# A change to a kernel

A Trainium2 kernel in Tile for eight cores. Each change is traced through the code before it is run; then its result is given, and at the end why.

## The inputs

From the reference program:

~~~python
D_MODEL = 1024
BATCH = 1
SEQ = 512
DEPTH = 2
HEAD_DIM = 64
GRID_W = 64
NA_HEADS = 4
NA_WIN_ROWS = 8
NA_WIN_COLS = 16
DIL_HEADS = 6
DIL_PATTERNS = ((128, 1), (512, 4), (2048, 16))
DIL_Q_BLOCK = 128
CONV_CH = 384
CONV_WIDTH = 31
ROPE_THETA = 10000.0
NORM_EPS = 1e-6
NEG_INF = -1e30
NA_W = NA_HEADS * HEAD_DIM
DIL_W = DIL_HEADS * HEAD_DIM
D_MIX = NA_W + DIL_W + CONV_CH
D_IN = 4 * NA_W + 4 * DIL_W + 3 * CONV_CH
kernel_name = "hybrid_na_dilated_conformer_block"
_drawn_inputs = setup_float32
def setup_float32(seed: int = 0) -> dict:
    key = jax.random.key(0)
    ks = jax.random.split(key, 13)
    f32 = jnp.float32
    x = jax.random.normal(ks[0], (BATCH, SEQ, D_MODEL), f32)
    norm_g = 1.0 + 0.01 * jax.random.normal(ks[1], (DEPTH, D_MODEL), f32)
    w_in = jax.random.normal(ks[2], (DEPTH, D_MODEL, D_IN), f32) * D_MODEL ** -0.5
    na_rpb = 0.02 * jax.random.normal(ks[3], (DEPTH, NA_HEADS, 2 * NA_WIN_ROWS - 1, 2 * NA_WIN_COLS - 1), f32)
    conv_w = jax.random.normal(ks[4], (DEPTH, CONV_WIDTH, CONV_CH), f32) * CONV_WIDTH ** -0.5
    conv_b = 0.01 * jax.random.normal(ks[5], (DEPTH, CONV_CH), f32)
    conv_ln_g = 1.0 + 0.01 * jax.random.normal(ks[6], (DEPTH, CONV_CH), f32)
    conv_ln_b = 0.01 * jax.random.normal(ks[7], (DEPTH, CONV_CH), f32)
    pw_w = jax.random.normal(ks[8], (DEPTH, CONV_CH, CONV_CH), f32) * CONV_CH ** -0.5
    pw_b = 0.01 * jax.random.normal(ks[9], (DEPTH, CONV_CH), f32)
    w_out = jax.random.normal(ks[10], (DEPTH, D_MIX, D_MODEL), f32) * D_MIX ** -0.5
    final_g = 1.0 + 0.01 * jax.random.normal(ks[11], (D_MODEL,), f32)
    return {"x": x, "norm_g": norm_g, "w_in": w_in, "na_rpb": na_rpb, "conv_w": conv_w,
            "conv_b": conv_b, "conv_ln_g": conv_ln_g, "conv_ln_b": conv_ln_b, "pw_w": pw_w,
            "pw_b": pw_b, "w_out": w_out, "final_g": final_g}
def setup_float32(seed=0):
    import zlib
    import numpy as np
    out = dict(_drawn_inputs(seed))
    spreads = {}
    factors = {'norm_g': 8.0,
     'na_rpb': 8.0,
     'conv_b': 8.0,
     'conv_ln_g': 8.0,
     'conv_ln_b': 8.0,
     'pw_b': 8.0,
     'final_g': 5.652}
    for name, (base, spread) in spreads.items():
        noise = np.random.default_rng([zlib.crc32(name.encode()), seed]).standard_normal(out[name].shape)
        drawn = base * np.exp(spread * noise) if base else spread * noise
        out[name] = __import__('jax').numpy.asarray(drawn.astype(out[name].dtype))
    for name, factor in factors.items():
        out[name] = (out[name] * factor).astype(out[name].dtype)
    return out
def setup_inputs():
    return {k: jnp.asarray(v).astype(jnp.bfloat16) for k, v in setup_float32(0).items()}
~~~

## The kernel

This version passes the check below.

~~~python
import numpy as np
import ml_dtypes
import concourse.bass as bass
from concourse import mybir
BF = mybir.dt.bfloat16
F32 = mybir.dt.float32
F32R = mybir.dt.float32r
HF = mybir.dt.float16
AF = mybir.ActivationFunctionType
ALU = mybir.AluOpType
AX = mybir.AxisListType
G8 = [list(range(8))]
NEG = -1e30
EPS = 1e-6
UNIT = float(np.log(2.0) / 53)
D, S, HD = 1024, 512, 64
TOK = 64
ORDER = ("""
ABa ABb ho QKa thb u2a QKb u2b bsh conv t2 t1 CG cv1:A cv2:A mix thg fp0 cga kf:A cgb qf fp1 Bt0
sendC S2 Bt1 SH S0 waitC qst S3 S1 A3 thsh qsm Z0 qsf A0 GK E3 A1 E0 cb R3 E1 R0 mu T3 ks1 T0 C3:A
Z1 cc A2 csq Z2 thf R1 Z3 E2 ks2 ss T1 vt:A ms R2 Ss pow C0:A V3 As C1:A V0 gs Es V1 T2 dg gsh rb
C2:A Rs res yn Ts yg V2 Cs:A yf tny Vs act sendY ysh pw sendS hb waitY yc out1 waitS yk4 out2 out3
""".split(), """
QKa ABa ho ABb SH thb CG qst u2b thsh u2a QKb thg gsh cgb GK t1 cga t2 mix ks2 conv kf:A ks1 qf thf
gs S0 cv1:A S1 cv2:A A0 S2 qsm Z0 sendC A2 qsf E0 Z1 A1 E2 S3 waitC res cb E1 Ss A3 mu Z2 cc E3 R1
Z3 As T1 csq vt:A R3 ss Es ms R2 T3 pow R0 C3:A T2 Rs T0 C2:A dg V3 C0:V C1:A rb Ts yn V2 Cs:A yg V1
V0 Vs tny yf ysh act sendY sendS pw hb waitY out1 yc waitS yk4 out2 out3
""".split())
TB = (0, 1, 2)
BANK = (
    dict(zab=0, zqk=1, cps=2, zcg=3, qmp=4, fp0=5, fp1=6, S2=0, zsh=1, S0=2, S3=3, S1=4, qsm=5,
         zv=6, zgk=5, mu=3, P3=2, P0=4, ss=3, P1=2, Ss=0, P2=3, rb=6, xo=4, Ps=0, pwp=2),
    dict(zqk=0, zab=1, zsh=2, zcg=3, zgk=4, qmp=5, cps=6, S0=1, S1=2, S2=3, qsm=0, zv=5, S3=4,
         xo=6, Ss=1, mu=0, P1=3, ss=2, P3=4, P2=0, P0=1, rb=5, Ps=2, pwp=4),
)
def input_shard_spec():
    every = ("core_a", "core_b", "hbm")
    return {
        "x": (None, every, None),
        "conv_w": (None, None, every),
    }
def _tables():
    bf = ml_dtypes.bfloat16
    ident = np.eye(128, dtype=np.float32)
    mix = np.zeros((128, 128), np.float32)
    for d in range(64):
        sw = (d + 32) % 64
        mix[d, d] = 1
        mix[64 + sw, d] = 1
        mix[sw, 64 + d] = 1
        mix[64 + d, 64 + d] = 1
    pair = np.zeros((128, 128), np.float32)
    for p in range(128):
        pair[p, p] = 1
        pair[p, (p + 64) % 128] = 1
    idb = np.zeros((128, 48), np.float32)
    for c in range(48):
        idb[c, c] = 1
        idb[64 + c, c] = 1
    flip = np.zeros((128, 128), np.float32)
    for q in range(64):
        flip[q, 63 - q] = 1
        flip[64 + q, 127 - q] = 1
    swap = np.zeros((128, 128), np.float32)
    for p in range(128):
        swap[p, 64 * (p // 64) + (p % 64 + 32) % 64] = 1
    consts = np.concatenate([ident, mix, pair, idb, flip, swap], axis=1).astype(bf)
    inv = 10000.0 ** (-np.arange(32, dtype=np.float64) * 2.0 / 64)
    ang = np.arange(S, dtype=np.float64)[None, :] * inv[:, None]
    rot = np.stack([np.concatenate([np.cos(ang)] * 2, 0),
                    np.concatenate([np.sin(ang), -np.sin(ang)], 0)], 1).astype(np.float32)
    p = np.arange(128)[:, None]
    u = np.arange(1024)[None, :]
    delta = u - p - 448
    m = ((np.abs(delta) <= 64).astype(int)
         + ((np.abs(delta) <= 256) & (delta % 4 == 0)).astype(int)
         + (delta % 16 == 0).astype(int))
    dil = np.array([7.6e31, 0.0, -53.0, -84.0])[m].astype(bf)
    c = np.arange(64)
    cs = np.clip(c - 8, 0, 48)
    j = np.arange(64)
    win = (j[None, :] >= cs[:, None]) & (j[None, :] < cs[:, None] + 16)
    na = np.tile(np.where(win, 0.0, 7.6e31), (2, 16)).astype(bf)
    cmt = np.stack([na] * 4 + [dil] * 4).reshape(1024, 1024)
    bst = np.stack([dil[:, 448 - 128 * (r % 4):960 - 128 * (r % 4)] for r in range(8)]).reshape(1024, S)
    sel = np.zeros((8, 128, 4), np.float32)
    sel[:4] = (0, 1, 0, -1)
    sel[4:] = (1, 0, 0, 0)
    return consts, rot, cmt, bst, sel.reshape(1024, 4)
def kernel(tc, ins, outs):
    nc = tc.nc
    pid = nc.partition_id()
    consts_np, rot_np, cm_np, bst_np, sel_np = _tables()
    consts_d = nc.inline_tensor(consts_np, name="consts_d")
    rot_d = nc.inline_tensor(rot_np, name="rot_d")
    cm_d = nc.inline_tensor(cm_np, name="cm_d")
    bst_d = nc.inline_tensor(bst_np, name="bst_d")
    sel_d = nc.inline_tensor(sel_np, name="sel_d")
    rpbs = nc.dram_tensor("rpbs", [2, 640], BF)
    out = outs[0][0]
    V, A, P_, T = nc.vector, nc.scalar, nc.gpsimd, nc.tensor
    sbp = tc.sbuf_pool(name="sb", bufs=1)
    wkp = tc.sbuf_pool(name="wk", bufs=1)
    psp = tc.psum_pool(name="ps", bufs=1)
    with sbp as sb, wkp as wk, psp as ps, tc.manual_schedule():
        def psum(b, name="pz"):
            return ps.tile([128, S], F32, name=name, tag=f"b{b}", bufs=1)
        x_own = sb.tile([64, D], BF, name="x_own")
        nc.sync.dma_start(x_own[:], ins["x"][0])
        cst = sb.tile([128, 688], BF, name="cst")
        nc.sync.dma_start(cst[:], consts_d[:])
        ident, mix, pair, idb = cst[:, 0:128], cst[:, 128:256], cst[:, 256:384], cst[:, 384:432]
        flip = cst[:, 432:560]
        rts = sb.tile([64, 2, S], F32, name="rts")
        nc.sync.dma_start(rts[:], rot_d[:])
        gT = sb.tile([128, 2, 8], BF, name="gT")
        with nc.allow_non_contiguous_dma(reason="small vectors"):
            nc.sync.dma_start(gT[:], ins["norm_g"].rearrange("l (p m) -> p l m", p=128))
        sel = sb.tile([128, 4], F32, name="sel")
        wd = [sb.tile([31, 48], BF, name=f"wd{l}") for l in range(2)]
        nc.sync.dma_start(wd[0][:], ins["conv_w"][0])
        W = []
        for l in range(2):
            W.append(dict(
                qk=sb.tile([128, 8, 128], BF, name=f"wqk{l}"),
                gk=sb.tile([128, 8, 128], BF, name=f"wgk{l}"),
                v=sb.tile([128, 8, 128], BF, name=f"wv{l}"),
                sh=sb.tile([128, 8, 128], BF, name=f"wsh{l}"),
                ab=sb.tile([128, 8, 112], BF, name=f"wab{l}"),
                cg=sb.tile([128, 8, 64], BF, name=f"wcg{l}"),
                wo=sb.tile([128, 8, D], BF, name=f"wo{l}"),
                pw=sb.tile([128, 3, 384], BF, name=f"wpw{l}"),
            ))
            P_.memset(W[l]["ab"][:, :, 48:64], 0.0)
            P_.memset(W[l]["cg"][:, :, 48:64], 0.0)
        hi = pid // 4
        blk = pid % 4
        def fullcol(jj):
            return bass.ds(pid * 64 + hi * (768 + 128 * jj) + 256 * jj, 64)
        def shcol(jj):
            return bass.ds(hi * 64 + (1024 + 256 + 384 * jj), 64)
        def load(l, *names, eng=nc.sync):
            wi = ins["w_in"][l].rearrange("(p m) c -> p m c", p=128)
            w = W[l]
            wo = ins["w_out"][l]
            for n in names:
                cols = dict(qk=(fullcol(0), fullcol(1)), gk=(fullcol(3), shcol(1)), v=(fullcol(2), shcol(2)),
                            sh=(shcol(0), shcol(3))).get(n)
                if cols:
                    eng.dma_start(w[n][:, :, 0:64], wi[:, :, cols[0]])
                    eng.dma_start(w[n][:, :, 64:128], wi[:, :, cols[1]])
                elif n == "ab":
                    nc.sync.dma_start(w["ab"][:, :, 0:48], wi[:, :, bass.ds(pid * 48 + 2560, 48)])
                    nc.sync.dma_start(w["ab"][:, :, 64:112], wi[:, :, bass.ds(pid * 48 + 2944, 48)])
                elif n == "cg":
                    nc.sync.dma_start(w["cg"][:, :, 0:48], wi[:, :, bass.ds(pid * 48 + 3328, 48)])
                elif n == "pw":
                    nc.sync.dma_start(w["pw"][:], ins["pw_w"][l].rearrange("(p j) n -> p j n", p=128))
                elif n == "wo1":
                    nc.sync.dma_start(w["wo"][:, 4, :], wo[512:640, :])
                    nc.sync.dma_start(w["wo"][:, 5:8, :], wo[640:1024, :].rearrange("(p j) d -> p j d", p=128))
                elif n == "wo2":
                    nc.sync.dma_start(w["wo"][:, 0:4, :], wo[0:512, :].rearrange("(p k) d -> p k d", p=128))
                elif n == "rg":
                    src = rpbs[l:l + 1, :]
                    ap = bass.AP(tensor=src.tensor, offset=src.offset + 80 - 79, ap=[[1, 64], [31, 17], [1, 64]])
                    nc.sync.dma_start(rg[l][:], ap)
                elif n == "prm":
                    with nc.allow_non_contiguous_dma(reason="small vectors"):
                        for i, nm in enumerate(("conv_b", "conv_ln_g", "conv_ln_b", "pw_b")):
                            nc.sync.dma_start(prm_b[:, :, i, :], ins[nm].rearrange("l (p j) -> p l j", p=128))
                elif n == "cm":
                    nc.sync.dma_start(cm[:], cm_d[bass.ds(pid * 128, 128)])
                elif n == "bst":
                    nc.sync.dma_start(bst[:], bst_d[bass.ds(pid * 128, 128)])
                elif n == "fg":
                    for hh in range(2):
                        nc.sync.dma_start(fgb[64 * hh:64 * hh + 64, :],
                                          ins["final_g"][512 * hh:512 * hh + 512].unsqueeze(0).to_broadcast([64, 512]))
                elif n == "sel":
                    nc.sync.dma_start(sel[:], sel_d[bass.ds(pid * 128, 128)])
                elif n == "wd1":
                    nc.sync.dma_start(wd[1][:], ins["conv_w"][1])
                else:
                    raise KeyError(n)
        zpad = sb.tile([2, 2, 80], BF, name="zpad")
        prm_b = sb.tile([128, 2, 4, 3], BF, name="prm_b")
        prm = sb.tile([128, 2, 4, 3], F32, name="prm")
        rt = sb.tile([128, 2, S], F32, name="rt")
        rtq = sb.tile([64, 2, 128], F32, name="rtq")
        cm = sb.tile([128, 1024], BF, name="cm")
        bst = sb.tile([128, S], BF, name="bst")
        bsh = sb.tile([128, S], F32, name="bsh")
        rg = [sb.tile([64, 17, 64], BF, name=f"rg{l}") for l in range(2)]
        Bt = [sb.tile([128, 1024], F32, name=f"Bt{l}") for l in range(2)]
        fgb = sb.tile([128, S], BF, name="fgb")
        gate = sb.tile([1, 8], HF, name="gate")
        gate_d = nc.dram_tensor("gate_d", [1, 8], HF)
        ngate = [0]
        def hold(src):
            g = ngate[0]
            ngate[0] += 1
            P_.tensor_copy(gate[:, g:g + 1], src)
            nc.sync.dma_start(gate_d[:, g:g + 1], gate[:, g:g + 1])
        V.memset(zpad[:], 0.0)
        onesh = sb.tile([128, 128], HF, name="onesh")
        V.memset(onesh[:], 1.0)
        onesw = sb.tile([128, S], HF, name="onesw")
        V.memset(onesw[:], 1.0)
        load(0, "qk")
        load(0, "ab", "sel")
        mhalf = sb.tile([128, 1], F32, name="mhalf")
        V.memset(mhalf[:], -0.5)
        ones = sb.tile([128, 128], BF, name="ones")
        V.memset(ones[:], 1.0)
        onesf = sb.tile([64, 128], F32, name="onesf")
        V.memset(onesf[:], 1.0)
        u2 = [sb.tile([112, 272], HF, name=f"u2{l}") for l in range(2)]
        wqt = [sb.tile([128, 2, 16], BF, name=f"wqt{l}") for l in range(2)]
        Wc = [sb.tile([112, 16, 112], BF, name=f"wc{l}") for l in range(2)]
        for l in range(2):
            V.memset(u2[l][:], 0.0)
            V.memset(wqt[l][:], 0.0)
            V.memset(Wc[l][:, :, 48:64], 0.0)
        def warm_up(n):
            if not n:
                return
            warm = psum(6)
            for i in range(n):
                T.matmul(warm[:], onesh[:], onesw[:], start=True, stop=True)
        warm_up(9)
        xs = wk.tile([64, 4], F32, name="xs")
        xsq = wk.tile([64, D], BF, name="xsq")
        A.activation(xsq[:, 0:512], x_own[:, 0:512], AF.Square, accum_out=xs[:, 0:1])
        V.tensor_tensor_reduce(xsq[:, 512:1024], x_own[:, 512:1024], x_own[:, 512:1024], 1.0, 0.0,
                               ALU.mult, ALU.add, xs[:, 1:2])
        V.tensor_tensor(xs[:, 2:3], xs[:, 0:1], xs[:, 1:2], ALU.add)
        V.tensor_scalar(xs[:, 2:3], xs[:, 2:3], 1.0 / D, EPS, ALU.mult, ALU.add)
        P_.tensor_tensor(xs[:, 3:4], xs[:, 2:3], mhalf[0:64, :], ALU.pow)
        P_.dma_start(bass.AP(tensor=rpbs.tensor if hasattr(rpbs, "tensor") else rpbs, offset=0,
                            ap=[[640, 2], [545, 2], [1, 80]]), zpad[:])
        P_.dma_start(rpbs[:, 80:545],
                    ins["na_rpb"].rearrange("l h a b -> l h (a b)")[:, bass.ds(blk, 1), :]
                    .rearrange("l h n -> l (h n)"))
        gTf = sb.tile([128, 2, 8], F32, name="gTf")
        V.tensor_copy(gTf[:], gT[:])
        identf = sb.tile([64, 64], F32, name="identf")
        V.tensor_copy(identf[:], ident[0:64, 0:64])
        identr = sb.tile([128, 128], F32R, name="identr")
        V.tensor_copy(identr[:], ident)
        identh = sb.tile([128, 128], HF, name="identh")
        A.copy(identh[:], ident)
        mixr = sb.tile([128, 128], F32R, name="mixr")
        A.copy(mixr[:], mix)
        swapr = sb.tile([128, 128], F32R, name="swapr")
        A.copy(swapr[:], cst[:, 560:688])
        dgh = wk.tile([64, 64], BF, name="dgh")
        V.tensor_scalar(dgh[:], ident[0:64, 0:64], xs[:, 3:4], None, ALU.mult)
        dgl = wk.tile([64, 64], BF, name="dgl")
        V.scalar_tensor_tensor(dgl[:], ident[0:64, 0:64], xs[:, 3:4], dgh[:], ALU.mult, ALU.subtract)
        xn = psum("o")[:].rearrange("p (m t) -> p m t", m=8)
        for m in range(8):
            T.matmul(xn[:, m, :], x_own[:, m::8], dgh[:], start=True, stop=False)
            T.matmul(xn[:, m, :], x_own[:, m::8], dgl[:], start=False, stop=True)
        halves = [slice(0, 4), slice(4, 8)]
        def gather_h(l, mine):
            h = sb.tile([128, 8, 8, 64], HF, name=f"h{l}")
            with tc.collective(replica_groups=G8, shared_outs=[h[:]], sems=2) as cc:
                for i, ms_ in enumerate(halves):
                    cc.remote_dma_broadcast_einops(h[:, ms_], mine[:, ms_], remote_sem=cc.sems[i],
                                                   repeat="R p m t -> S p m R t")
                hold(mine[0:1, 4, 0:1])
                for i, ms_ in enumerate(halves):
                    cc.wait_inc(cc.sems[i], 16, acquire=[h[:, ms_]])
            return h
        flips = sb.tile([64, 64], BF, name="flips")
        def build_wc(l):
            wtp = psum(5)
            T.matmul(wtp[0:48, 0:31], wd[l][:], ident[0:31, 0:31], start=True, stop=True)
            wtp = wtp[0:48]
            q = wqt[l]
            V.tensor_scalar(q[0:48, 0, :], wtp[:, 0:31:2], 0.5, None, ALU.mult)
            V.tensor_scalar(q[64:112, 0, 0:15], wtp[:, 1:31:2], 0.5, None, ALU.mult)
            V.tensor_scalar(q[0:48, 1, 1:16], wtp[:, 1:31:2], 0.5, None, ALU.mult)
            V.tensor_scalar(q[64:112, 1, :], wtp[:, 0:31:2], 0.5, None, ALU.mult)
            for p in range(2):
                V.tensor_tensor(Wc[l][:, :, 64 * p:64 * p + 48],
                                               idb[0:112].unsqueeze(1).to_broadcast([112, 16, 48]),
                                               q[0:112, p, :].unsqueeze(2).to_broadcast([112, 16, 48]), ALU.mult)
        def bias_mm(l, hh, b):
            fp = psum(b, "fp")
            for half in range(2):
                r0 = 8 * hh + 1 - half
                T.matmul(fp[64 * half:64 * half + 64, :], flips[:],
                         rg[l][:, r0:r0 + 8, :].rearrange("p a b -> p (a b)"), start=True, stop=True)
            return fp
        def bias_add(l, hh, fp):
            c5 = slice(512 * hh, 512 * hh + 512)
            V.scalar_tensor_tensor(Bt[l][:, c5], cm[:, c5], UNIT, fp[:], ALU.mult, ALU.add)
        def sum_rows(src, b):
            ss = psum(b, "ss")
            for i, a in enumerate(src):
                T.matmul(ss[0:64, 0:1], a, ones[:, 0:1], start=(i == 0), stop=(i == len(src) - 1))
            return ss
        def rstd(ss, scale, ms):
            V.tensor_scalar(ms[:, 0:1], ss[0:64, 0:1], scale, EPS, ALU.mult, ALU.add)
        def rpow(ms):
            P_.tensor_tensor(ms[:, 1:2], ms[:, 0:1], mhalf[0:64, :], ALU.pow)
        def rdiag(ms):
            dg = wk.tile([64, 64], F32, name="dg")
            V.tensor_scalar(dg[:], identf[:], ms[:, 1:2], None, ALU.mult)
            return dg
        def rbcast(dg, b):
            rb = psum(b, "rb")
            T.matmul(rb[:, 0:64], onesf[:], dg[:], start=True, stop=True)
            return rb
        mine0 = wk.tile([128, 8, 64], HF, name="mine0")
        for ms_ in halves:
            V.tensor_tensor(mine0[:, ms_], xn[:, ms_], gTf[:, 0, ms_].unsqueeze(2).to_broadcast([128, 4, 64]), ALU.mult)
        h = gather_h(0, mine0)
        V.tensor_scalar(rt[0:64, 0, :], rts[:, 0, :], sel[0:64, 0:1], sel[0:64, 1:2], ALU.mult, ALU.add)
        A.activation(rt[64:128, 0, :], rts[:, 0, :], AF.Identity, scale=sel[0:64, 0:1], bias=sel[0:64, 1:2])
        V.tensor_scalar(rt[0:64, 1, :], rts[:, 1, :], sel[0:64, 0:1], None, ALU.mult)
        A.activation(rt[64:128, 1, :], rts[:, 1, :], AF.Copy, scale=sel[0:64, 0:1])
        V.tensor_scalar(flips[:], flip[0:64, 0:64], sel[0:64, 3:4], None, ALU.mult)
        warm_up(13)
        build_wc(0)
        load(0, "rg", "cm", "gk", "cg", "v", "sh", "bst", "wd1", "prm", "pw", "wo1", "wo2")
        for l in range(2):
            w = W[l]
            hf = h[:].rearrange("p m r t -> p m (r t)")
            def zmm(z, wt, ms_):
                for m in ms_:
                    T.matmul(z, wt[:, m, :], hf[:, m, :], start=(m == 0), stop=(m == 7))
            t1 = wk.tile([128, S], F32R, name="t1")
            t2 = wk.tile([128, S], F32R, name="t2")
            qf = wk.tile([64, S], F32R, name="qf")
            kf = wk.tile([64, S], F32R, name="kf")
            ho = wk.tile([128, 8, 128], HF, name="ho")
            thb = wk.tile([112, S], F32, name="thb")
            thg = wk.tile([128, 256], F32, name="thg")
            csrc = wk.tile([48, 8, 128], HF, name="csrc")
            crec = wk.tile([128, 3, 128], HF, name="crec")
            cb = wk.tile([128, 3, 64], HF, name="cb")
            ccn = wk.tile([128, 3, 64], F32, name="ccn")
            csq = wk.tile([128, 3, 64], BF, name="csq")
            yn = wk.tile([128, 3, 64], F32, name="yn")
            tny = wk.tile([128, 3, 64], F32, name="tny")
            act = wk.tile([128, 3, 64], HF, name="act")
            hb = wk.tile([128, 3, 64], F32, name="hb")
            yc = wk.tile([128, 3, 64], HF, name="yc")
            lms = wk.tile([64, 2], F32, name="lms")
            ks = wk.tile([128, S], F32R, name="ks")
            qst = wk.tile([128, 128], F32R, name="qst")
            qsf = wk.tile([128, 128], F32R, name="qsf")
            thf = wk.tile([64, S], F32, name="thf")
            gs = wk.tile([64, S], F32, name="gs")
            thsh = wk.tile([128, 128], F32, name="thsh")
            gsh = wk.tile([64, 128], F32, name="gsh")
            vt = wk.tile([128, 4, 128], HF, name="vt")
            yf = wk.tile([64, 8, 64], HF, name="yf")
            yr = wk.tile([128, 4, 64], HF, name="yr")
            ysh = wk.tile([64, 128], HF, name="ysh")
            yshr = wk.tile([64, 8, 128], HF, name="yshr")
            yk4 = wk.tile([128, 64], HF, name="yk4")
            o = psum("o")
            P = {}
            X = {}
            def bk(n):
                if n not in P:
                    P[n] = psum(BANK[l][n], n)
                return P[n]
            def cp(e, out_, in_):
                if e == "A":
                    A.copy(out_, in_)
                else:
                    V.tensor_copy(out_, in_)
            def gated(out_, th, z):
                V.scalar_tensor_tensor(out_, th, 1.0, z, ALU.add, ALU.mult)
            def lnb(i):
                return prm[:, l, i, :].unsqueeze(2).to_broadcast([128, 3, 64])
            def st_Z(t):
                for m in range(8):
                    T.matmul(bk("zv")[:, 128 * t:128 * t + 128], hf[:, m, 128 * t:128 * t + 128], w["v"][:, m, :],
                             start=(m == 0), stop=(m == 7))
            def st_CG():
                for m in range(8):
                    for hh in range(2):
                        T.matmul(bk("zcg")[64 * hh:64 * hh + 64, 0:256], w["cg"][:, m, :],
                                 hf[:, m, 256 * hh:256 * hh + 256], start=(m == 0), stop=(m == 7))
            def st_cg(hh):
                rows = slice(64 * hh, 64 * hh + 48)
                gated(csrc[:, 4 * hh:4 * hh + 4, 64:128], thg[rows, :].rearrange("p (s t) -> p s t", t=64),
                      bk("zcg")[rows, 0:256].rearrange("p (s t) -> p s t", t=64))
            def st_conv():
                for jj in range(16):
                    T.matmul(bk("cps")[0:112, 0:256], Wc[l][:, jj, :], u2[l][:, jj:jj + 256],
                             start=(jj == 0), stop=(jj == 15))
            def st_cv(e, ph):
                cp(e, csrc[:, :, ph:64:2], bk("cps")[64 * ph:64 * ph + 48, 0:256].rearrange("p (s t) -> p s t", t=32))
            def st_SH():
                for m in range(8):
                    T.matmul(bk("zsh")[:, 0:128], w["sh"][:, m, :], ho[:, m, :], start=(m == 0), stop=(m == 7))
            def st_mix():
                T.matmul(bk("qmp")[:], identr[:], t1[:], start=True, stop=False)
                T.matmul(bk("qmp")[:], swapr[:], t2[:], start=False, stop=True)
            def st_qst():
                V.tensor_tensor(qst[0:64, :], bk("zsh")[0:64, 0:128], rtq[:, 0, :], ALU.mult)
                V.tensor_tensor(qst[64:128, :], bk("zsh")[0:64, 0:128], rtq[:, 1, :], ALU.mult)
            def q_of(u):
                return qsf[:] if u == "s" else qf[:, 128 * int(u):128 * int(u) + 128]
            def st_S(u):
                T.matmul(bk("S" + u)[:], q_of(u), ks[:] if u == "s" else kf[:], start=True, stop=True)
            def st_A(u):
                bias = bsh[:] if u == "s" else Bt[l][:, 448 - 128 * int(u):960 - 128 * int(u)]
                X["sc" + u] = wk.tile([128, S], F32, name="sc", bufs=3)
                X["st" + u] = wk.tile([128, 4], F32, name="st", bufs=6)
                V.tensor_tensor_reduce(X["sc" + u][:], bk("S" + u)[:], bias, 1.0, 3e38, ALU.add, ALU.min,
                                       X["st" + u][:, 1:2])
            def st_E(u):
                st = X["st" + u]
                X["pr" + u] = wk.tile([128, S], HF, name="pr", bufs=5)
                A.activation(X["pr" + u][:], X["sc" + u][:], AF.Exp, bias=st[:, 1:2], scale=-1.0, accum_out=st[:, 2:3])
            def st_R(u):
                st = X["st" + u]
                V.reciprocal(st[:, 3:4], st[:, 2:3])
                X["dg" + u] = wk.tile([128, 128], HF, name="dgn", bufs=5)
                V.tensor_scalar(X["dg" + u][:], identh[:], st[:, 3:4], 0.5, ALU.mult, ALU.mult)
            def st_T(u):
                for t in range(4):
                    T.matmul(bk("P" + u)[:, 128 * t:128 * t + 128], X["pr" + u][:, 128 * t:128 * t + 128],
                             X["dg" + u][:], start=True, stop=True)
            def st_C(e, u):
                X["pT" + u] = wk.tile([128, S], HF, name="pT", bufs=5)
                cp(e, X["pT" + u][:], bk("P" + u)[:])
            def st_V(u):
                v0 = 64 if u == "s" else 0
                oT = o[64:128, 0:128] if u == "s" else o[0:64, 128 * int(u):128 * int(u) + 128]
                for t in range(4):
                    T.matmul(oT, vt[:, t, v0:v0 + 64], X["pT" + u][:, 128 * t:128 * t + 128],
                             start=(t == 0), stop=(t == 3))
            def st_sendC():
                X["cc"] = cc = tc.collective(replica_groups=G8, shared_outs=[crec[:]], sems=1)
                X["c"] = cc = cc.__enter__()
                cc.remote_dma_broadcast_einops(
                    crec[:], csrc[:],
                    remote_sem=cc.sems[0], rearrange="R (i j) S f -> S (R i) j f", sizes={"i": 16, "j": 3})
                if l == 0:
                    hold(csrc[0:1, 0, 0:1])
                    load(1, "rg", "qk", "ab", "gk")
                    P_.tensor_copy(prm[:], prm_b[:])
            def st_waitC():
                X["c"].wait_inc(X["c"].sems[0], 16, acquire=[crec[:]])
                X["cc"].__exit__(None, None, None)
            def st_sendY():
                X["cc"] = cc = tc.collective(replica_groups=G8, shared_outs=[yr[:], yshr[:]], sems=2)
                X["c"] = cc = cc.__enter__()
                cc.remote_dma_broadcast_einops(
                    yr[:], yf[:],
                    remote_sem=cc.sems[0], rearrange="R (i k) S t -> S (R i) k t", sizes={"i": 16, "k": 4})
            def st_sendS():
                cc = X["c"]
                cc.remote_dma_broadcast_einops(yshr[:], ysh[:], remote_sem=cc.sems[1], repeat="R p t -> S p R t")
                if l == 0:
                    hold(ysh[0:1, 0:1])
                    load(1, "cg", "v", "sh")
            def st_waitY():
                X["c"].wait_inc(X["c"].sems[0], 16, acquire=[yr[:]])
            def st_waitS():
                X["c"].wait_inc(X["c"].sems[1], 16, acquire=[yshr[:]])
                X["cc"].__exit__(None, None, None)
            def st_yk4():
                yfl = yshr[:].rearrange("p r t -> p (r t)")
                P_.tensor_copy(yk4[0:64, :], yfl[:, bass.ds(pid * 64, 64)])
                P_.tensor_copy(yk4[64:128, :], yfl[:, bass.ds(pid * 64 + 512, 64)])
            def st_mu():
                for jj in range(3):
                    T.matmul(bk("mu")[:, 0:64], onesh[:], cb[:, jj, :], start=(jj == 0), stop=(jj == 2))
            def st_pw():
                for jo in range(3):
                    for jj in range(3):
                        T.matmul(bk("pwp")[:, 64 * jo:64 * jo + 64], w["pw"][:, jj, jo::3], act[:, jj, :],
                                 start=(jj == 0), stop=(jj == 2))
            def st_yg():
                for jj in range(3):
                    V.tensor_scalar(yn[:, jj, :], yn[:, jj, :], prm[:, l, 1, jj:jj + 1], prm[:, l, 2, jj:jj + 1],
                                    ALU.mult, ALU.add)
            def st_hb():
                for jj in range(3):
                    V.tensor_scalar(hb[:, jj, :], bk("pwp")[:, 64 * jj:64 * jj + 64], 0.5, prm[:, l, 3, jj:jj + 1],
                                    ALU.mult, ALU.add)
            def st_res():
                xo = bk("xo")
                if l == 0:
                    for m in range(8):
                        T.matmul(xo[:, 64 * m:64 * m + 64], x_own[:, m::8], ident[0:64, 0:64], start=m == 0,
                                 stop=False, skip_group_check=True)
                else:
                    for hh in range(2):
                        rows = slice(64 * hh, 64 * hh + 64)
                        first = True
                        for xx in (xhi, xlo):
                            for m in range(8):
                                T.matmul(xo[rows, m::8], xx[:, m, :], ident[:, rows], start=first, stop=False,
                                         skip_group_check=True)
                                first = False
            def st_bsh():
                P_.tensor_copy(rtq[:], rts[:, :, bass.ds(blk * 128, 128)])
                P_.tensor_scalar(bsh[:], bst[:], UNIT, None, ALU.mult)
            def yt(k):
                return yr[:, k, :] if k < 4 else yk4[:] if k == 4 else yc[:, k - 5, :]
            def st_out(ks_):
                xo = bk("xo")
                if l == 0:
                    for m in range(8):
                        for k in ks_:
                            T.matmul(xo[:, 64 * m:64 * m + 64], w["wo"][:, k, m::8], yt(k), start=False,
                                     stop=k == 7, skip_group_check=True)
                else:
                    for k in ks_:
                        for hh in range(2):
                            rows = slice(64 * hh, 64 * hh + 64)
                            T.matmul(xo[rows, :], yt(k), w["wo"][:, k, 512 * hh:512 * hh + 512], start=False,
                                     stop=(k == 7), skip_group_check=True)
            steps = dict(
                QKa=lambda: zmm(bk("zqk")[:], w["qk"], range(4)), QKb=lambda: zmm(bk("zqk")[:], w["qk"], range(4, 8)),
                ABa=lambda: zmm(bk("zab")[0:112], w["ab"], range(4)),
                ABb=lambda: zmm(bk("zab")[0:112], w["ab"], range(4, 8)),
                GK=lambda: zmm(bk("zgk")[:], w["gk"], range(8)), CG=st_CG, SH=st_SH, mix=st_mix, conv=st_conv,
                t1=lambda: V.tensor_tensor(t1[:], bk("zqk")[:], rt[:, 0, :], ALU.mult),
                t2=lambda: V.tensor_tensor(t2[:], bk("zqk")[:], rt[:, 1, :], ALU.mult),
                ho=lambda: P_.tensor_copy(ho[:], hf[:, :, bass.ds(blk * 128, 128)]),
                qf=lambda: A.activation(qf[:], bk("qmp")[0:64, :], AF.Copy, scale=-0.125),
                kf=lambda e: cp(e, kf[:], bk("qmp")[64:128, :]),
                thb=lambda: A.activation(thb[64:112, :], bk("zab")[64:112, :], AF.Tanh, scale=0.5),
                u2a=lambda: gated(u2[l][0:48, 8:264], thb[64:112, 1::2], bk("zab")[0:48, 1::2]),
                u2b=lambda: gated(u2[l][64:112, 7:263], thb[64:112, 0::2], bk("zab")[0:48, 0::2]),
                thg=lambda: A.activation(thg[:], bk("zcg")[:, 0:256], AF.Tanh, scale=0.5),
                cga=lambda: st_cg(0), cgb=lambda: st_cg(1),
                cv1=lambda e: st_cv(e, 0), cv2=lambda e: st_cv(e, 1),
                qst=st_qst,
                qsm=lambda: T.matmul(bk("qsm")[:, 0:128], mixr[:], qst[:], start=True, stop=True),
                qsf=lambda: A.activation(qsf[:], bk("qsm")[:, 0:128], AF.Copy, scale=-0.125),
                thsh=lambda: A.activation(thsh[64:128, :], bk("zsh")[64:128, 0:128], AF.Tanh, scale=0.5),
                gsh=lambda: gated(gsh[:], thsh[64:128, :], bk("zsh")[64:128, 0:128]),
                ks1=lambda: V.tensor_tensor(ks[0:64, :], bk("zgk")[64:128, :], rts[:, 0, :], ALU.mult),
                ks2=lambda: V.tensor_tensor(ks[64:128, :], bk("zgk")[64:128, :], rts[:, 1, :], ALU.mult),
                thf=lambda: A.activation(thf[:], bk("zgk")[0:64, :], AF.Tanh, scale=0.5),
                gs=lambda: gated(gs[:], thf[:], bk("zgk")[0:64, :]),
                vt=lambda e: cp(e, vt[:].rearrange("p t c -> p (t c)"), bk("zv")[:]),
                sendC=st_sendC, waitC=st_waitC, sendY=st_sendY, sendS=st_sendS, waitY=st_waitY, waitS=st_waitS,
                yk4=st_yk4, res=st_res, bsh=st_bsh,
                cb=lambda: V.tensor_tensor(cb[:], crec[:, :, 0:64], lnb(0), ALU.add),
                mu=st_mu,
                cc=lambda: V.scalar_tensor_tensor(ccn[:], bk("mu")[:, 0:64].unsqueeze(1).to_broadcast([128, 3, 64]),
                                                  -1.0 / 384, cb[:], ALU.mult, ALU.add),
                csq=lambda: A.activation(csq[:], ccn[:], AF.Square),
                ss=lambda: P.update(ss=sum_rows([csq[:, jj, :] for jj in range(3)], BANK[l]["ss"])),
                ms=lambda: rstd(P["ss"], 1.0 / 384, lms), pow=lambda: rpow(lms),
                dg=lambda: X.update(dg=rdiag(lms)),
                rb=lambda: P.update(rb=rbcast(X["dg"], BANK[l]["rb"])),
                yn=lambda: V.tensor_tensor(yn[:], ccn[:], P["rb"][:, 0:64].unsqueeze(1).to_broadcast([128, 3, 64]),
                                           ALU.mult),
                yg=st_yg,
                tny=lambda: A.activation(tny[:], yn[:], AF.Tanh, scale=0.5),
                act=lambda: gated(act[:], tny[:], yn[:]), pw=st_pw, hb=st_hb,
                yc=lambda: V.scalar_tensor_tensor(yc[:], hb[:], 0.5, crec[:, :, 64:128], ALU.mult, ALU.mult),
                yf=lambda: V.tensor_tensor(yf[:].rearrange("p s t -> p (s t)"), o[0:64, :], gs[:], ALU.mult),
                ysh=lambda: V.tensor_tensor(ysh[:], o[64:128, 0:128], gsh[:], ALU.mult),
                out1=lambda: st_out(range(4)), out2=lambda: st_out((4,)), out3=lambda: st_out((5, 6, 7)),
            )
            for hh in range(2):
                steps[f"fp{hh}"] = lambda hh=hh: P.update({f"fp{hh}": bias_mm(l, hh, BANK[l][f"fp{hh}"])})
                steps[f"Bt{hh}"] = lambda hh=hh: bias_add(l, hh, P[f"fp{hh}"])
            for t in range(4):
                steps[f"Z{t}"] = lambda t=t: st_Z(t)
            for u in "0123s":
                for f, n in ((st_S, "S"), (st_A, "A"), (st_E, "E"), (st_R, "R"), (st_T, "T"), (st_V, "V")):
                    steps[n + u] = lambda f=f, u=u: f(u)
                steps["C" + u] = lambda e, u=u: st_C(e, u)
            for name in ORDER[l]:
                n, _, e = name.partition(":")
                if e:
                    steps[n](e)
                else:
                    steps[n]()
            xo = P["xo"]
            if l == 0:
                x1 = xo[:].rearrange("p (m t) -> p m t", m=8)
                for hh in range(2):
                    P[f"fp{hh}"] = bias_mm(1, hh, TB[hh])
                sq = wk.tile([128, 8, 64], BF, name="sq")
                for ms_ in halves:
                    A.activation(sq[:, ms_], x1[:, ms_], AF.Square)
                xg = wk.tile([128, 8, 64], F32, name="xg")
                V.tensor_tensor(xg[:], x1, gTf[:, 1, :].unsqueeze(2).to_broadcast([128, 8, 64]), ALU.mult)
                xms = wk.tile([64, 2], F32, name="xms")
                ss = sum_rows([sq[:, m, :] for m in range(8)], TB[2])
                rstd(ss, 1.0 / D, xms)
                rpow(xms)
                bias_add(1, 0, P["fp0"])
                warm_up(5)
                rb = rbcast(rdiag(xms), TB[2])
                mine1 = wk.tile([128, 8, 64], HF, name="mine1")
                for ms_ in halves:
                    V.tensor_tensor(mine1[:, ms_], xg[:, ms_], rb[:, 0:64].unsqueeze(1).to_broadcast([128, 4, 64]), ALU.mult)
                h = gather_h(1, mine1)
                xhi = sb.tile([128, 8, 64], BF, name="xhi")
                A.copy(xhi[:], x1)
                xlo = sb.tile([128, 8, 64], BF, name="xlo")
                V.tensor_tensor(xlo[:], x1, xhi[:], ALU.subtract)
                bias_add(1, 1, P["fp1"])
                load(1, "pw", "wo1", "wo2", "fg")
                build_wc(1)
                warm_up(12)
            else:
                fsq = wk.tile([128, S], BF, name="fsq")
                fst = wk.tile([128, 4], F32, name="fst")
                A.activation(fsq[:], xo[:], AF.Square, accum_out=fst[:, 0:1])
                fsb = wk.tile([128, 2], BF, name="fsb")
                V.tensor_copy(fsb[:, 0:1], fst[:, 0:1])
                V.tensor_tensor(fsb[:, 1:2], fst[:, 0:1], fsb[:, 0:1], ALU.subtract)
                fss = psum(TB[2], "fss")
                T.matmul(fss[:, 0:1], pair, fsb[:, 0:1], start=True, stop=False)
                T.matmul(fss[:, 0:1], pair, fsb[:, 1:2], start=False, stop=True)
                V.tensor_scalar(fst[:, 1:2], fss[:, 0:1], 1.0 / D, EPS, ALU.mult, ALU.add)
                P_.tensor_tensor(fst[:, 2:3], fst[:, 1:2], mhalf[:, 0:1], ALU.pow)
                fo = wk.tile([128, S], BF, name="fo")
                V.scalar_tensor_tensor(fo[:], xo[:], fst[:, 2:3], fgb[:], ALU.mult, ALU.mult)
                fall = sb.tile([128, 8, S], BF, name="fall")
                with tc.collective(replica_groups=G8, shared_outs=[fall[:]], sems=1) as cc:
                    cc.remote_dma_broadcast_einops(fall[:], fo[:], remote_sem=cc.sems[0], repeat="R p f -> S p R f")
                    cc.wait_inc(cc.sems[0], 16, acquire=[fall[:]])
                for hh in range(2):
                    eng = nc.sync if hh else nc.scalar
                    eng.dma_start(out[:, 512 * hh:512 * hh + 512].rearrange("(r t) f -> t r f", r=8),
                                  fall[64 * hh:64 * hh + 64])
~~~

## The check

Each version is built for the chip and then run in the instruction-level simulator with its race detector on. The run must end, and the outputs must be finite and agree with the reference within bounds. A version can fail by a data race, a semaphore race, a deadlock, NaN or inf, wrong values, a read of memory that it has not written, or a refusal by the build. The simulator fills memory that was never written with NaN and refuses most reads of bytes that still belong to an earlier tile. Tile gives a tile its slot at its first write; tiles of one tag take their slots in the order in which the code first writes them, while other ready work may be reordered; a deadlock over slots is found when the kernel is built. The race detector takes semaphore waits and drains, with what follows from them, as order. Queue order serves between TensorE's matmuls and transposes, except in the row-tile case below; on another engine it does not order a compute instruction's write after an earlier compute instruction's read, whatever the distance. It also counts as data races, when nothing orders them, two engines on one PSUM bank and 32-partition quadrant, reads included; two matmuls from different row tiles of one tiling mode into one bank and quadrant; and two Pool instructions in which different Q7 cores both read or both write the same 16 partitions, the cores being counted from each operand's start partition. A wait on an engine's compute instruction covers its earlier compute instructions. Most reads of SBUF or PSUM bytes last written under another tensor's name are refused, padding included.

## Change 1, to the kernel above

~~~diff
--- before.py
+++ after.py
@@ -16,22 +16,22 @@
 D, S, HD = 1024, 512, 64
 TOK = 64
 ORDER = ("""
-ABa ABb ho QKa thb u2a QKb u2b bsh conv t2 t1 CG cv1:A cv2:A mix thg fp0 cga kf:A cgb qf fp1 Bt0
-sendC S2 Bt1 SH S0 waitC qst S3 S1 A3 thsh qsm Z0 qsf A0 GK E3 A1 E0 cb R3 E1 R0 mu T3 ks1 T0 C3:A
-Z1 cc A2 csq Z2 thf R1 Z3 E2 ks2 ss T1 vt:A ms R2 Ss pow C0:A V3 As C1:A V0 gs Es V1 T2 dg gsh rb
-C2:A Rs res yn Ts yg V2 Cs:A yf tny Vs act sendY ysh pw sendS hb waitY yc out1 waitS yk4 out2 out3
+ABa ABb ho QKa thb u2b QKb u2a conv t1 t2 CG cv2:A cv1:A mix thg fp0 cgb qf cga fp1 kf:A Bt0 sendC
+SH Bt1 S2 thsh S0 S1 A2 waitC S3 bsh Z0 A1 E2 Z1 A0 E1 GK R2 A3 E0 cb E3 R0 qst mu T0 ks2 qsm T2 qsf
+cc Z2 C0:A ks1 C2:A Z3 R3 csq Ss R1 vt:A ss As T3 thf V2 ms C3:A gsh V0 gs pow T1 Es V3 dg C1:A rb
+Rs yn V1 yg Ts res Cs:A yf tny Vs sendY act ysh pw sendS waitY hb out1 yc waitS yk4 out2 out3a out3b
 """.split(), """
-QKa ABa ho ABb SH thb CG qst u2b thsh u2a QKb thg gsh cgb GK t1 cga t2 mix ks2 conv kf:A ks1 qf thf
-gs S0 cv1:A S1 cv2:A A0 S2 qsm Z0 sendC A2 qsf E0 Z1 A1 E2 S3 waitC res cb E1 Ss A3 mu Z2 cc E3 R1
-Z3 As T1 csq vt:A R3 ss Es ms R2 T3 pow R0 C3:A T2 Rs T0 C2:A dg V3 C0:V C1:A rb Ts yn V2 Cs:A yg V1
-V0 Vs tny yf ysh act sendY sendS pw hb waitY out1 yc waitS yk4 out2 out3
+ABa QKa ho QKb GK t1 t2 ABb thf ks1 mix thb SH qf u2b CG kf:A qst u2a thsh gsh conv gs thg cga cgb
+ks2 S0 cv2:A S2 cv1:A A0 S3 S1 sendC A3 qsm Z0 qsf E0 A2 Z1 waitC E3 Z2 cb A1 Z3 E2 R3 mu Ss E1 cc
+T3 As res csq R0 Es ss R1 T0 ms R2 vt:A T1 pow Rs T2 C1:A C3:V Ts C0:A V1 dg Cs:V C2:A rb V0 yn V2
+yg V3 Vs yf tny ysh act sendY sendS pw waitY hb out1 waitS yk4 yc out2 out3
 """.split())
-TB = (0, 1, 2)
+TB = (2, 3, 4)
 BANK = (
-    dict(zab=0, zqk=1, cps=2, zcg=3, qmp=4, fp0=5, fp1=6, S2=0, zsh=1, S0=2, S3=3, S1=4, qsm=5,
-         zv=6, zgk=5, mu=3, P3=2, P0=4, ss=3, P1=2, Ss=0, P2=3, rb=6, xo=4, Ps=0, pwp=2),
-    dict(zqk=0, zab=1, zsh=2, zcg=3, zgk=4, qmp=5, cps=6, S0=1, S1=2, S2=3, qsm=0, zv=5, S3=4,
-         xo=6, Ss=1, mu=0, P1=3, ss=2, P3=4, P2=0, P0=1, rb=5, Ps=2, pwp=4),
+    dict(zab=0, zqk=1, cps=2, zcg=3, qmp=4, fp0=5, fp1=6, zsh=0, S2=1, S0=2, S1=3, S3=4, zv=5,
+         zgk=6, mu=1, P0=3, qsm=2, P2=4, Ss=2, ss=1, P3=3, P1=4, rb=5, Ps=2, xoA=1, xoB=1, pwp=0),
+    dict(zab=0, zqk=1, zgk=2, qmp=3, zsh=4, zcg=5, cps=6, S0=1, S2=3, S3=0, S1=4, qsm=5, zv=2,
+         mu=6, Ss=1, P3=5, xo=0, ss=3, P0=4, P1=6, P2=1, Ps=3, rb=2, pwp=6),
 )
 def input_shard_spec():
     every = ("core_a", "core_b", "hbm")
@@ -207,8 +207,12 @@
         V.memset(onesh[:], 1.0)
         onesw = sb.tile([128, S], HF, name="onesw")
         V.memset(onesw[:], 1.0)
-        load(0, "qk")
-        load(0, "ab", "sel")
+        nc.sync.dma_start(bass.AP(tensor=rpbs.tensor if hasattr(rpbs, "tensor") else rpbs, offset=0,
+                            ap=[[640, 2], [545, 2], [1, 80]]), zpad[:])
+        load(0, "qk", "ab", "sel")
+        nc.sync.dma_start(rpbs[:, 80:545],
+                    ins["na_rpb"].rearrange("l h a b -> l h (a b)")[:, bass.ds(blk, 1), :]
+                    .rearrange("l h n -> l (h n)"))
         mhalf = sb.tile([128, 1], F32, name="mhalf")
         V.memset(mhalf[:], -0.5)
         ones = sb.tile([128, 128], BF, name="ones")
@@ -228,7 +232,7 @@
             warm = psum(6)
             for i in range(n):
                 T.matmul(warm[:], onesh[:], onesw[:], start=True, stop=True)
-        warm_up(9)
+        warm_up(8)
         xs = wk.tile([64, 4], F32, name="xs")
         xsq = wk.tile([64, D], BF, name="xsq")
         A.activation(xsq[:, 0:512], x_own[:, 0:512], AF.Square, accum_out=xs[:, 0:1])
@@ -237,11 +241,6 @@
         V.tensor_tensor(xs[:, 2:3], xs[:, 0:1], xs[:, 1:2], ALU.add)
         V.tensor_scalar(xs[:, 2:3], xs[:, 2:3], 1.0 / D, EPS, ALU.mult, ALU.add)
         P_.tensor_tensor(xs[:, 3:4], xs[:, 2:3], mhalf[0:64, :], ALU.pow)
-        P_.dma_start(bass.AP(tensor=rpbs.tensor if hasattr(rpbs, "tensor") else rpbs, offset=0,
-                            ap=[[640, 2], [545, 2], [1, 80]]), zpad[:])
-        P_.dma_start(rpbs[:, 80:545],
-                    ins["na_rpb"].rearrange("l h a b -> l h (a b)")[:, bass.ds(blk, 1), :]
-                    .rearrange("l h n -> l (h n)"))
         gTf = sb.tile([128, 2, 8], F32, name="gTf")
         V.tensor_copy(gTf[:], gT[:])
         identf = sb.tile([64, 64], F32, name="identf")
@@ -325,7 +324,7 @@
         V.tensor_scalar(flips[:], flip[0:64, 0:64], sel[0:64, 3:4], None, ALU.mult)
         warm_up(13)
         build_wc(0)
-        load(0, "rg", "cm", "gk", "cg", "v", "sh", "bst", "wd1", "prm", "pw", "wo1", "wo2")
+        load(0, "rg", "cm", "gk", "cg", "v", "sh", "bst", "wd1", "prm", "pw")
         for l in range(2):
             w = W[l]
             hf = h[:].rearrange("p m r t -> p m (r t)")
@@ -447,6 +446,7 @@
                     remote_sem=cc.sems[0], rearrange="R (i j) S f -> S (R i) j f", sizes={"i": 16, "j": 3})
                 if l == 0:
                     hold(csrc[0:1, 0, 0:1])
+                    load(0, "wo1", "wo2")
                     load(1, "rg", "qk", "ab", "gk")
                     P_.tensor_copy(prm[:], prm_b[:])
             def st_waitC():
@@ -490,12 +490,12 @@
                     V.tensor_scalar(hb[:, jj, :], bk("pwp")[:, 64 * jj:64 * jj + 64], 0.5, prm[:, l, 3, jj:jj + 1],
                                     ALU.mult, ALU.add)
             def st_res():
-                xo = bk("xo")
                 if l == 0:
                     for m in range(8):
-                        T.matmul(xo[:, 64 * m:64 * m + 64], x_own[:, m::8], ident[0:64, 0:64], start=m == 0,
+                        T.matmul(xo_of(m), x_own[:, m::8], ident[0:64, 0:64], start=m % 4 == 0,
                                  stop=False, skip_group_check=True)
                 else:
+                    xo = bk('xo')
                     for hh in range(2):
                         rows = slice(64 * hh, 64 * hh + 64)
                         first = True
@@ -509,14 +509,16 @@
                 P_.tensor_scalar(bsh[:], bst[:], UNIT, None, ALU.mult)
             def yt(k):
                 return yr[:, k, :] if k < 4 else yk4[:] if k == 4 else yc[:, k - 5, :]
-            def st_out(ks_):
-                xo = bk("xo")
+            def xo_of(m):
+                return bk("xoA" if m < 4 else "xoB")[:, 64 * (m % 4):64 * (m % 4) + 64]
+            def st_out(ks_, ms=range(8)):
                 if l == 0:
-                    for m in range(8):
+                    for m in ms:
                         for k in ks_:
-                            T.matmul(xo[:, 64 * m:64 * m + 64], w["wo"][:, k, m::8], yt(k), start=False,
+                            T.matmul(xo_of(m), w["wo"][:, k, m::8], yt(k), start=False,
                                      stop=k == 7, skip_group_check=True)
                 else:
+                    xo = bk('xo')
                     for k in ks_:
                         for hh in range(2):
                             rows = slice(64 * hh, 64 * hh + 64)
@@ -568,6 +570,7 @@
                 yf=lambda: V.tensor_tensor(yf[:].rearrange("p s t -> p (s t)"), o[0:64, :], gs[:], ALU.mult),
                 ysh=lambda: V.tensor_tensor(ysh[:], o[64:128, 0:128], gsh[:], ALU.mult),
                 out1=lambda: st_out(range(4)), out2=lambda: st_out((4,)), out3=lambda: st_out((5, 6, 7)),
+                out3a=lambda: st_out((5, 6, 7), range(4)), out3b=lambda: st_out((5, 6, 7), range(4, 8)),
             )
             for hh in range(2):
                 steps[f"fp{hh}"] = lambda hh=hh: P.update({f"fp{hh}": bias_mm(l, hh, BANK[l][f"fp{hh}"])})
@@ -584,16 +587,15 @@
                     steps[n](e)
                 else:
                     steps[n]()
-            xo = P["xo"]
             if l == 0:
-                x1 = xo[:].rearrange("p (m t) -> p m t", m=8)
+                x1 = [P[n][:, 0:256].rearrange("p (m t) -> p m t", m=4) for n in ("xoA", "xoB")]
                 for hh in range(2):
                     P[f"fp{hh}"] = bias_mm(1, hh, TB[hh])
                 sq = wk.tile([128, 8, 64], BF, name="sq")
-                for ms_ in halves:
-                    A.activation(sq[:, ms_], x1[:, ms_], AF.Square)
                 xg = wk.tile([128, 8, 64], F32, name="xg")
-                V.tensor_tensor(xg[:], x1, gTf[:, 1, :].unsqueeze(2).to_broadcast([128, 8, 64]), ALU.mult)
+                for ms_, x in zip(halves, x1):
+                    A.activation(sq[:, ms_], x, AF.Square)
+                    V.tensor_tensor(xg[:, ms_], x, gTf[:, 1, ms_].unsqueeze(2).to_broadcast([128, 4, 64]), ALU.mult)
                 xms = wk.tile([64, 2], F32, name="xms")
                 ss = sum_rows([sq[:, m, :] for m in range(8)], TB[2])
                 rstd(ss, 1.0 / D, xms)
@@ -606,14 +608,17 @@
                     V.tensor_tensor(mine1[:, ms_], xg[:, ms_], rb[:, 0:64].unsqueeze(1).to_broadcast([128, 4, 64]), ALU.mult)
                 h = gather_h(1, mine1)
                 xhi = sb.tile([128, 8, 64], BF, name="xhi")
-                A.copy(xhi[:], x1)
+                for ms_, x in zip(halves, x1):
+                    A.copy(xhi[:, ms_], x)
                 xlo = sb.tile([128, 8, 64], BF, name="xlo")
-                V.tensor_tensor(xlo[:], x1, xhi[:], ALU.subtract)
+                for ms_, x in zip(halves, x1):
+                    V.tensor_tensor(xlo[:, ms_], x, xhi[:, ms_], ALU.subtract)
                 bias_add(1, 1, P["fp1"])
                 load(1, "pw", "wo1", "wo2", "fg")
                 build_wc(1)
                 warm_up(12)
             else:
+                xo = P["xo"]
                 fsq = wk.tile([128, S], BF, name="fsq")
                 fst = wk.tile([128, 4], F32, name="fst")
                 A.activation(fsq[:], xo[:], AF.Square, accum_out=fst[:, 0:1])
~~~

### Trace

1. The diff, hunk by hunk.
 - `ORDER`: both step lists rewritten; layer 0 now ends `out2 out3a out3b`.
 - `TB`: (0, 1, 2) becomes (2, 3, 4), the banks of the between-layer `fp0`, `fp1` and the sums.
 - `BANK`: both tables rewritten. Layer 0 loses `xo=4` and gains `xoA=1, xoB=1`; layer 1 has `xo=0`.
 - Preamble: the `zpad` and `na_rpb` DMAs into `rpbs` move from the Pool queue to `nc.sync`, around `load(0, "qk", "ab", "sel")`.
 - `warm_up(9)` becomes `warm_up(8)` on tag b6.
 - `wo1`, `wo2` of layer 0 load in `st_sendC`, after its `hold`.
 - `st_res`, `st_out`: layer 0 writes through `xo_of(m)`, with `start=m % 4 == 0`; `out3a` covers m 0..3, `out3b` m 4..7.
 - Tail: `x1` becomes a list of two [128, 4, 64] views; `sq`, `xg`, `xhi`, `xlo` go by halves; `xo = P["xo"]` moves to the last layer.

2. Do the `rpbs` writers still precede the reader? `zpad` has its memset before the first sync DMA. The `na_rpb` DMA writes columns 80..544, the zero DMA 0..79 and 545..624. The reader, `load(0, "rg", ...)`, comes later on sync and reads up to 1 + 63 + 31*16 + 63 = 623. All three name the DRAM tensor `rpbs`, so Tile's tracking of reads after writes makes the wait; the Trainium skill's DMA page says that a shared queue would not order them by itself. The semaphore is Tile's, so this closes.

3. `wo` of layer 0: is it written before `out1`? `sendC` stands far ahead of `out1` in the list, and the write and read name the same tile `wo0`. Dependency tracking supplies the wait. Closed.

4. Layer 0 bank users in order, each next first write checked against the last reader of the one before.
 - b0: zab (last `u2a`), zsh (`SH` later; last `gsh`), pwp (`pw` after `gsh`).
 - b2: cps (`cv2`, `cv1`), S0 (`A0`), qsm, read by `qsf`, Ss (`As`), Ps (`Cs`). Each follows.
 - b3: zcg (`cgb`, `cga`), S1 (`A1`), P0 (`C0:A`), P3 (`T3` after `C0:A`).
 - b4: qmp (`qf`, `kf:A`), S3 (`A3`), P2 (`C2:A`), P1 (`T1` after it).
 - b5: fp0 (`Bt0`), zv (`vt:A`), rb. b6: fp1 (`Bt1`), zgk (`gs`), later the warm-up.
 - b1: zqk (`t2`), S2 (`A2`), mu (`cc`), ss (`ms`), then xoA and xoB.
 All but the last pair of b1 run end to end.

5. SBUF rings in layer 0: `sc` has bufs=3. The first writes are A2, A1, A0, A3, As; `E2` precedes `A3`, so the fourth has a freed slot, and `E1` precedes `As`. `st` has six for five units, and `pr`, `dgn`, `pT` have five each. `bsh` (which also writes `rtq`) precedes `qst` and `As`. `u2b` ahead of `u2a` writes other rows, and `conv` follows both. Nothing stalls here.

6. The pair on b1. Does `xoA=1, xoB=1` make one tile or two? `bk(n)` keys on the name: `if n not in P: P[n] = psum(BANK[l][n], n)`. `psum` is `ps.tile([128, S], F32, name=name, tag=f"b{b}", bufs=1)`. So xoA and xoB are two tiles of tag `b1`, each a whole 2 KiB bank, and the tag has a single slot.

7. Running `st_res` at l=0. m=0: `xo_of(0)` is xoA columns 0..63, `start=True`; xoA is first written and takes the slot once ss, last read by `ms`, is released. m=1..3 write columns 64..255. m=4: `xo_of(4)` calls `bk("xoB")`, a second tile of `b1`, and its first write needs that slot, which frees only when every access to xoA has finished.

8. Which xoA accesses remain? In code order after `res`: `out1` runs `for m in ms: for k in ks_:` with m=0..3 on xoA, so 16 matmuls there; then `out2` with 4 and `out3a` with 12. After the list, `A.activation(sq[:, ms_], x, ...)` and the `xg` product read it, and later `A.copy(xhi[:, ms_], x)` and the `xlo` subtraction. All come after m=4 of `res` in the code.

9. Could those later accesses run first, so that xoA is released? The out matmuls are on TensorE, behind the m=4 matmul of `res` on the same queue under `tc.manual_schedule()`. The Trainium skill's TensorE page says that matmuls start and complete in program order; only weight loads are pulled ahead. Even a reordering would not help: `xlo` is subtracted from `x1` after `gather_h(1, ...)`, and `mine1` depends on `xg` and `ss`, which depend on the xoB half through `sq[:, 4:8]`. `sum_rows` takes all eight m, so a reader of xoA needs xoB's values. The cycle is closed: xoB's slot waits for xoA's release, and that release waits for work that needs xoB.

10. Might the two tiles silently alias instead? If so, m=4 with `start=True` would overwrite columns 0..255 of the same bank. But a one-slot tag does not hand out the slot while its holder has accessors left, so the stall at the slot comes before any numbers.

11. Layer 1 banks, briefly.
 - b0: zab, S3, xo (`res` after `A3`). b1: zqk, S0, Ss, P2. b2: zgk, zv, rb.
 - b3: qmp, S2, ss, Ps. b4: zsh, S1, P0. b5: zcg, qsm, P3. b6: cps, mu, P1, pwp.
 Each first write follows the previous tile's last reader in the list (for instance `T3` after `qsf`, `pw` after `C1:A`). `fss` in b4 follows `C0:A`. No second cycle shows.

12. Operands of the new tail: `x1[i]` is a [128, 4, 64] fp32 PSUM view, read by ScalarE and VectorE with one PSUM input each, legal on both.

13. Weighing: every other place closes, while the b1 pair fails on every schedule. One slot is asked for by xoB at the fifth matmul of `res` while xoA is still live to the end of the layer. The forecast is a slot deadlock that the build finds before any value is computed.

Verdict before the run: it deadlocks (chance of passing: 3 in 100).

### Result

The version deadlocked.

~~~text
concourse.bass_interp.DeadlockException: Deadlock detected!
Tile xoB_609 (needed by I-610, InstMatmult from kernel.py::495) is waiting for a slot of tag 'b1' of pool 'ps' (bufs=1); all of that tag's slots are held by xoA_604.
If the tiles on a line above must be live at the same time, raise bufs= for their tag or give some of them another tag.
Core 0, ins I-611, InstMatmult from kernel.py::495 deadlocked waiting for instruction I-610, InstMatmult from kernel.py::495 to start in instruction I-611
Core 0, ins I-612, InstMatmult from kernel.py::495 deadlocked waiting for instruction I-610, InstMatmult from kernel.py::495 to start in instruction I-612
Core 0, ins I-618, InstMatmult from kernel.py::439 deadlocked waiting for instruction I-613, InstMatmult from kernel.py::495 to start in instruction I-618
Core 0, ins I-619, InstMatmult from kernel.py::439 deadlocked waiting for instruction I-618, InstMatmult from kernel.py::439 to start in instruction I-619
Core 0, ins I-620, InstMatmult from kernel.py::439 deadlocked waiting for instruction I-619, InstMatmult from kernel.py::439 to start in instruction I-620
Core 0, ins I-621, InstMatmult from kernel.py::439 deadlocked waiting for instruction I-620, InstMatmult from kernels/tile_own_a
~~~

## Trying a fix

Steps 6 to 9 found it: I-610 is the fifth `res` matmul, whose first write of xoB_609 wants tag b1's single slot, held by xoA_604. The message is cut. xoB needs another bank; 5 is free after `yn`, whereas 6 would block the tail's warm-up.

~~~diff
--- before.py
+++ after.py
@@ -30,5 +30,5 @@
 BANK = (
     dict(zab=0, zqk=1, cps=2, zcg=3, qmp=4, fp0=5, fp1=6, zsh=0, S2=1, S0=2, S1=3, S3=4, zv=5,
-         zgk=6, mu=1, P0=3, qsm=2, P2=4, Ss=2, ss=1, P3=3, P1=4, rb=5, Ps=2, xoA=1, xoB=1, pwp=0),
+         zgk=6, mu=1, P0=3, qsm=2, P2=4, Ss=2, ss=1, P3=3, P1=4, rb=5, Ps=2, xoA=1, xoB=5, pwp=0),
     dict(zab=0, zqk=1, zgk=2, qmp=3, zsh=4, zcg=5, cps=6, S0=1, S2=3, S3=0, S1=4, qsm=5, zv=2,
          mu=6, Ss=1, P3=5, xo=0, ss=3, P0=4, P1=6, P2=1, Ps=3, rb=2, pwp=6),
~~~

xoA follows `ms` on b1 and xoB follows `yn` on b5, both before `res`. The tail uses banks 2, 3, 4 and 6; `build_wc(1)` asks for 5 only after the `xlo` subtractions. Each half opens its own bank with `start=True`, so no sums are cleared. No memory is added. The remaining risk is a fault in the new orders or moved loads that the deadlock hid; the listed bank successions all close. Chance of passing: 90 in 100.

The patched version passed the check.

The patched version passed, so no second fault lay behind the stall in the simulated run; it was not run on a chip. The patch cures the fault for the check: xoA and xoB no longer contend for one slot. It gives up no hunk of the change. The slot waits that it brings are those of bank 5, where xoB follows `yn` and `build_wc(1)` follows xoB. The claim that bank 6 would block the tail's warm-up was not tried, and no hunk, the `rpbs` move included, was tested alone.

## Why change 1 failed

The deciding rule is that a one-slot tag cannot hold two tiles that are live together. It comes from the message's advice on `bufs=` and from `bufs=1` in `psum`. Before the change, layer 0 had a single `xo` tile, in bank 4, whose eight column groups shared one slot, so nothing in `st_res` asked for a second tile.

On a chip. The build stops while the instructions are being ordered, so no program exists and nothing reaches a chip.

The trace in hindsight. The forecast was right, by the real cause. Steps 6 to 8 and the queue order in step 9 decided it.

Step 10 is false in "m=4 with `start=True` would overwrite columns 0..255": `xo_of(4)` is 64 columns, 0..63; m = 5..7 would write 64..255. The conclusion there does not need it.

Step 9 is false in "Even a reordering would not help" and in "a reader of xoA needs xoB's values". The `sq`, `xg`, `xhi` and `xlo` instructions on the first half take xoA's values alone, and `sum_rows` reads `sq`, not xoA. The cycle is closed by queue order, which step 9 gives first. The "every schedule" of step 13 therefore holds only with queue order kept. Step 9 also reverses the subtraction: `xhi` is subtracted from `x1` to give `xlo`.

The recount of step 8 holds: 16, 4 and 12 matmuls. The bank orders of steps 4 and 11 match the lists.

The result settles the doubt of step 10: the builder stalls at the slot and does not alias the tiles. The failing run did not put the `rpbs` move of step 2 or the layer 1 banks of step 11 to the test. The patched version keeps both unchanged and passed, which agrees with those steps.

To carry over. When one PSUM tile is split into two names, check the bank table: names that are live together need different tags where `bufs=1`. A tile first written while they live (here `pwp`, those in the `TB` banks and the warm-up's) needs another tag again wherever their last use depends, by data or by queue order, on that write or on work behind it.
